# A change to a kernel

A Trainium2 kernel in Tile. Each change is traced through the code before it is run; then its result is given, and at the end why.

## The inputs

From the reference program:

~~~python
D_MODEL = 1024
BATCH = 1
SEQ = 2048
DEPTH = 1
ATTN_HEADS = 4
ATTN_HEAD_DIM = 64
ATTN_V_DIM = 2 * ATTN_HEAD_DIM
ATTN_WIDTH = ATTN_HEADS * ATTN_V_DIM
QK_COLS = ATTN_HEADS * 2 * ATTN_HEAD_DIM
Q_BLOCK = 128
CONV_CHANNELS = D_MODEL // 2
CONV_WIDTH = 31
N_BRANCHES = 2
IN_COLS = 2 * QK_COLS + ATTN_WIDTH + 2 * CONV_CHANNELS + N_BRANCHES * D_MODEL
N_GROUPS = 4
EXPERTS_PER_GROUP = 8
N_EXPERTS = N_GROUPS * EXPERTS_PER_GROUP
EXPERT_FF = D_MODEL // 2
TOP_K = 2
MOE_BLOCK = 128
PLE_DIM = 256
EPS = 1e-6
kernel_name = "hybrid_diffattn_conformer_hmoe_block"
~~~

The reference program's inputs, by name, type and shape:

~~~text
x: float32 [1, 2048, 1024]
p: float32 [1, 1, 2048, 256]
norm_mix: float32 [1, 1024]
w_in: float32 [1, 1024, 4608]
b_conv_in: float32 [1, 1024]
b_gate: float32 [1, 2048]
q_norm: float32 [1, 2, 64]
k_norm: float32 [1, 2, 64]
lambda_q1: float32 [1, 64]
lambda_k1: float32 [1, 64]
lambda_q2: float32 [1, 64]
lambda_k2: float32 [1, 64]
subln: float32 [1, 128]
w_attn_out: float32 [1, 512, 1024]
conv_w: float32 [1, 31, 512]
conv_b: float32 [1, 512]
conv_ln_g: float32 [1, 512]
conv_ln_b: float32 [1, 512]
w_conv_out: float32 [1, 512, 1024]
b_conv_out: float32 [1, 1024]
w_o: float32 [1, 1024, 1024]
norm_ffn: float32 [1, 1024]
w_router_group: float32 [1, 1024, 4]
b_router_group: float32 [1, 4]
w_router_expert: float32 [1, 1024, 32]
b_router_expert: float32 [1, 32]
w1: float32 [1, 32, 1024, 512]
w3: float32 [1, 32, 1024, 512]
w2: float32 [1, 32, 512, 1024]
norm_ple: float32 [1, 1024]
w_ple_gate: float32 [1, 1024, 1024]
b_ple_gate: float32 [1, 1024]
w_ple_proj: float32 [1, 256, 1024]
~~~

## The kernel

This version passes the check below. Parts that the changes do not touch are left out, as marked.

~~~python
import math
from contextlib import ExitStack
import numpy as np
import concourse.bass as bass
import concourse.tile as tile
from concourse import mybir
F32 = mybir.dt.float32
F32R = mybir.dt.float32r
BF16 = mybir.dt.bfloat16
I32 = mybir.dt.int32
AF = mybir.ActivationFunctionType
ALU = mybir.AluOpType
AX = mybir.AxisListType
PSUM = bass.MemoryType.PSUM
DRAM = bass.MemoryType.DRAM
P = 128
S = 2048
D = 1024
NT = S // P
NK = D // P
H = 4
HD = 64
C = 512
CW = 31
EPS = 1e-6
LAM_INIT = 0.8 - 0.6 * math.exp(0.0)
NE = 32
NG = 4
EPG = 8
FF = 512
HALF = 1024
HT = HALF // P
NBLK = S // P
GATES_LATE = 12
PR_BUFS = 11
# ... lines 36 to 45 stand in the diff
FULL, PART = P, FEW
PLAN = [[FULL, FULL], [FULL, FULL, PART]] + [[FULL, FULL]] * 3 + [[FULL, PART]] * 11 + [[FULL]] * 9 + [[PART]] * 7
SLOTS = [PLAN[s // 2 if s % 2 == 0 else NE - 1 - s // 2] for s in range(NE)]
ATTN_PSUM = (4, 1, 2, 1)
COMMON = 2
GATE_LO = "gpsimd"
AT_ENG = "scalar"
LATE_FIRST = 0
LEAD = (2, 200)
UNIT_US = 1.25
PV = {}
_o = 0
for _n, _w in (
    ("g_mix", 8), ("b_ca", 4), ("b_cg", 4), ("b_gate", 16), ("qg", 1), ("kg", 1), ("subln", 1),
    ("conv_w", 4 * CW), ("conv_b", 4), ("ln_g", 4), ("ln_b", 4), ("b_co", 8), ("g_ffn", 8),
):
    PV[_n] = (_o, _o + _w)
    _o += _w
NPV = _o
def f32(ap):
    return ap.bitcast(F32)
def halves(x):
    return [x[:, :1024], x[:, 1024:]]
class K:
    def __init__(self, tc, A, out, stop=None):
        self.tc, self.nc, self.A, self.out = tc, tc.nc, A, out
        self.stop = stop
    def split(self, hi, lo, x, lo_eng=None):
        nc = self.nc
        nc.scalar.activation(hi, x, AF.Copy)
        (lo_eng or nc.vector).tensor_tensor(lo, x, f32(hi), ALU.subtract)
    def mm3(self, ps, lh, ll, rh, rl, start, stop):
        nc = self.nc
        nc.tensor.matmul(ps, lh, rh, start=start, stop=False)
        nc.tensor.matmul(ps, lh, rl, start=False, stop=False)
        nc.tensor.matmul(ps, ll, rh, start=False, stop=stop)
# ... lines 82 to 84 left out
    def build(self):
        tc, nc = self.tc, self.nc
        with ExitStack() as ctx:
            cp = ctx.enter_context(tc.tile_pool(name="const", bufs=1, reuse_waits="tile"))
            self.dr = ctx.enter_context(tc.tile_pool(name="scratch", bufs=1, space=DRAM, reuse_waits="tile"))
# ... lines 90 to 98 left out
            self.HD = dr.tile([S, D], F32, name="HD")
            self.T = dr.tile([S + PADS, D], F32, name="T")
            self.PJ = dr.tile([S // 2, D], F32, name="PJ")
            self.Y = dr.tile([2 * (S + PADS), D], F32, name="Y")
            self.ctx = ctx
            self.CT = dr.tile([4, P, S], F32, name="CT")
            with ExitStack() as uctx:
                self.up = uctx.enter_context(tc.tile_pool(name="u", bufs=1, reuse_waits="tile"))
# ... lines 107 to 112 left out
    def keep(self):
        cp = self.ctx.enter_context(self.tc.tile_pool(name="keep", bufs=1, reuse_waits="tile"))
        self.gl = cp.tile([P, NT, NG], F32, name="gl")
        self.nc.vector.memset(self.base, 0.0)
        self.dst = cp.tile([P, NBLK * NE], I32, name="dst")
        self.idx = cp.tile([P, NBLK * NE], I32, name="idx")
        self.slots = cp.tile([1, 3, NE], I32, name="slots")
        self.over = cp.tile([1, 1], I32, name="over")
        self.xp = self.ctx.enter_context(self.tc.tile_pool(name="xp", bufs=2, reuse_waits="tile"))
# ... lines 122 to 157 left out
    def rstd(self, pool, ss, shape, n, tag, bufs=None):
# ... lines 159 to 163 left out
    def mix(self):
        tc, nc, A = self.tc, self.nc, self.A
        with ExitStack() as ctx:
            sp = ctx.enter_context(tc.tile_pool(name="sp", bufs=2, reuse_waits="tile"))
            cvp = ctx.enter_context(tc.tile_pool(name="cv", bufs=1, reuse_waits="tile"))
            wp = ctx.enter_context(tc.tile_pool(name="w", bufs=4, reuse_waits="tile"))
            px = ctx.enter_context(tc.tile_pool(name="px", bufs=4, space=PSUM, reuse_waits="tile"))
            pp = ctx.enter_context(tc.tile_pool(name="pp", bufs=4, space=PSUM, reuse_waits="tile"))
# ... lines 172 to 175 left out
            def gate_weights(j):
                tiles = [wp.tile([P, 4, 384], dt, name=n, tag=n, bufs=b) for n, dt, b in (("wraw", F32, 2), ("wh", F32R, 4), ("wl", F32R, 4))]
                return self.gate_weights(j, [t.rearrange("p a b -> p (a b)")[:, :1024] for t in tiles])
            def weights(src, cols, parts=(0, 1), lo_eng=None):
                hs, ls = [], []
                for q in parts:
                    raw = wp.tile([P, 4, 384], F32, name="wraw", tag="wraw", bufs=2)[:, :, :cols]
                    nc.sync.dma_start(raw, src[q])
                    wh = wp.tile([P, 4, 384], F32R, name="wh", tag="wh")[:, :, :cols]
                    wl = wp.tile([P, 4, 384], F32R, name="wl", tag="wl")[:, :, :cols]
                    self.split(wh, wl, raw, lo_eng)
                    hs += [wh[:, i, :] for i in range(4)]
                    ls += [wl[:, i, :] for i in range(4)]
                return hs, ls
            steps = [("u", 0, 0), ("u", 0, 1)]
            for hf in range(2):
# ... lines 192 to 194 left out
                if hf == 0:
                    last = [[("gate", hf, j, (n,)) for j in range(ng - 3, ng)] for n in range(2)]
                    gates = gates[:-3] + last[0] + [("u", 1, 0)] + last[1] + [("u", 1, 1)]
# ... lines 198 to 203 left out
            held = {}
            def fetch(st):
                kind, hf, j, _ = st
                if st[:3] not in held:
# ... lines 208 to 211 left out
                    held[st[:3]] = w
                return held[st[:3]]
            u, nu, w, self.taps, self.todo = None, ([[] for _ in range(NK)], [[] for _ in range(NK)]), None, [], []
            for i, st in enumerate(steps):
                if st[0] == "u":
                    raw, also = None, ()
                    if i == 0:
                        co = cvp.tile([P, 4, HALF], F32, name="co", tag="co")
                        raw = [co[:, q, :].rearrange("p (k t) -> p k t", k=2) for q in range(4)]
# ... lines 221 to 223 left out
                    got = self.mix_u(st[1] * HALF, st[2], raw, also)
# ... lines 225 to 232 left out
                if kind == "conv" and j == 0:
                    u, nu = nu, ([[] for _ in range(NK)], [[] for _ in range(NK)])
# ... lines 235 to 238 left out
                nxt = [x for x in steps[i + 1 : i + 3] if x[0] != "u"]
                nw = fetch(nxt[0]) if nxt else None
# ... lines 241 to 255 left out
    def lam(self):
# ... lines 257 to 261 left out
        nc.vector.tensor_reduce(lam2, pr, AX.X, ALU.add)
# ... lines 263 to 267 left out
    def tick(self, us):
# ... lines 269 to 272 left out
        for _, f in due:
# ... lines 274 to 281 left out
    def mix_u(self, t0, n, raw=None, also=()):
# ... lines 283 to 285 left out
        src = A["xT"].rearrange("(k p) t -> p k t", p=P)
        ss = sp.tile([P, 4], F32, name="ss", tag="ss")
        for t in range(4):
            xt = sp.tile([P, D], F32, name="xt", tag=("qk", "vt")[t % 2])
            nc.sync.dma_start(xt, A["x"][a + t * P : a + (t + 1) * P, :])
            nc.scalar.activation(xt, xt, AF.Square, accum_out=ss[:, t : t + 1])
# ... lines 292 to 294 left out
        for i in range(4):
            if also and i % 2 == 0:
                also[1 + i // 2]()
            x = raw[i] if raw else sp.tile([P, 2, 512], F32, name="xT", tag=("qk", "vt")[i % 2])
            nc.sync.dma_start(x, src[:, 2 * i : 2 * i + 2, a : a + 512])
            xs += [x[:, j, :] for j in range(2)]
        r = self.rstd(sp, ss, [P, 4], D, "u")
        R = px.tile([P, 512], F32, name="R", tag="px")
        for t in range(4):
            nc.tensor.transpose(R[:, t * P : (t + 1) * P], r[:, t : t + 1].to_broadcast([P, P]), self.ident)
        for k, x in enumerate(xs):
            nc.vector.scalar_tensor_tensor(x, x, self.pv("g_mix", k), R, ALU.mult, ALU.mult)
            self.split(uh[k], ul[k], x, nc.gpsimd if k % U_POOL[0] == U_POOL[1] else nc.vector)
        return uh, ul
    def channel_major(self, w, u, c, n):
        ps = self.pp.tile([P, 512], F32, name="ps", tag="ps")
        cs = slice(c * P, (c + 1) * P)
        for k in range(NK):
            self.mm3(ps, w[0][k][:, cs], w[1][k][:, cs], u[0][k][n], u[1][k][n], k == 0, k == NK - 1)
# ... lines 314 to 341 left out
    def gate_weights(self, j, tiles, lo_eng=None):
        raw, wh, wl = tiles
        self.nc.sync.dma_start(raw, self.A["wg"][j])
        self.split(wh, wl, raw, lo_eng)
        return [[x[:, k * P : (k + 1) * P] for k in range(NK)] for x in (wh, wl)]
# ... lines 347 to 354 left out
    def mix_head(self, h, t0, w, u):
        nc, sp, px = self.nc, self.sp, self.px
        (wh, wl), (uh, ul) = w, u
        for g in range(2):
# ... lines 359 to 361 left out
            for i in range(4):
                ps = self.pp.tile([P, 512], F32, name="ps", tag="ps")[:, :384]
                ts = slice(i * P, (i + 1) * P)
                for k in range(NK):
                    self.mm3(ps, uh[k][g][:, ts], ul[k][g][:, ts], wh[k], wl[k], k == 0, k == NK - 1)
                self.tick(3.9)
                nc.scalar.copy(qk[:, i, :], ps[:, :256])
                sq = sp.tile([P, 256], F32, name="sq", tag="sq")
                nc.scalar.activation(sq, ps[:, :256], AF.Square)
                nc.vector.tensor_reduce(ss[:, i, :], sq.rearrange("p (s d) -> p s d", d=HD), AX.X, ALU.add)
# ... lines 372 to 400 left out
    def mix_ln(self, co, t0, n):
        nc, gp, px = self.nc, self.gp, self.px
        c = [co[:, j, n * 512 : (n + 1) * 512] for j in range(4)]
        def total(parts):
            acc = gp.tile([P, 512], F32, name="lnacc", tag="lnacc", bufs=2)
            nc.gpsimd.tensor_tensor(acc, parts(0), parts(1), ALU.add)
            for j in (2, 3):
                nc.gpsimd.tensor_tensor(acc, acc, parts(j), ALU.add)
            return acc
# ... lines 410 to 413 left out
        def centre():
# ... lines 415 to 420 left out
            sq = total(square)
# ... lines 422 to 428 left out
        sums = total(lambda j: c[j])
        self.after(LN_AFTER[0] + n * 5, centre)
    def attn(self):
        tc, nc = self.tc, self.nc
        with ExitStack() as ctx:
            kp = ctx.enter_context(tc.tile_pool(name="kv", bufs=2, reuse_waits="tile"))
            sp = ctx.enter_context(tc.tile_pool(name="asp", bufs=2, reuse_waits="tile"))
            self.pS = ctx.enter_context(tc.tile_pool(name="pS", bufs=ATTN_PSUM[0], space=PSUM, reuse_waits="tile"))
            self.pO = ctx.enter_context(tc.tile_pool(name="pO", bufs=ATTN_PSUM[1], space=PSUM, reuse_waits="tile"))
            self.pT = ctx.enter_context(tc.tile_pool(name="pT", bufs=ATTN_PSUM[2], space=PSUM, reuse_waits="tile"))
            self.pp = ctx.enter_context(tc.tile_pool(name="pG", bufs=ATTN_PSUM[3], space=PSUM, reuse_waits="tile"))
# ... lines 440 to 445 left out
            groups = [(h, g) for h in range(H) for g in range(NT // 2)]
            def probs(h, g):
# ... lines 448 to 457 left out
                for l, src in enumerate((self.QH, self.QL)):
                    v = f32(src[h, :, g * 256 : (g + 1) * 256]).rearrange("(m d) s -> d m s", m=2)
# ... lines 460 to 466 left out
            for n, hg in enumerate(groups):
                with ExitStack() as lead:
                    if n < LEAD[0]:
                        lead.enter_context(tc.high_priority(LEAD[1]))
# ... lines 471 to 474 left out
                if n:
                    with ExitStack() as lead:
                        if n <= LEAD[0]:
                            lead.enter_context(tc.high_priority(LEAD[1]))
                        self.attn_out(*last)
                last = pr
            self.attn_out(*last)
# ... lines 482 to 485 left out
    def attn_probs(self, h, g, Qt, Kt):
# ... lines 487 to 493 left out
        for qi in range(2):
# ... lines 495 to 497 left out
            pr = [sp.tile([P, 2, 512], F32, name="pr", tag="pr", bufs=PR_BUFS) for _ in ws]
            for m in range(2):
# ... lines 500 to 505 left out
                for c, w in enumerate(ws):
                    n = max(w, 256)
                    last = c == nch - 1
# ... lines 509 to 512 left out
                    nc.tensor.matmul(sc[:, :n], Qt[:, 2 * m + 1, qs], ks, start=False, stop=not last)
                    if last:
                        nc.tensor.matmul(sc[:, w - P : w], self.identb, self.maskb, start=False, stop=True)
                    nc.vector.tensor_reduce(nm[:, qi, m, c : c + 1], sc[:, :w], AX.X, ALU.max, negate=True)
                    if not common[m]:
                        exps([c], nm[:, qi, m, c : c + 1])
                if common[m]:
                    t = nm[:, qi, m, 0:1]
                    if nch > 1:
                        t = top[:, qi, m : m + 1]
                        nc.vector.tensor_reduce(t, nm[:, qi, m, :nch], AX.X, ALU.min)
# ... lines 524 to 528 left out
        if not common[1]:
            a, fv = nm[:, :, 1, :nch], s[:, :, :nch]
            nc.vector.tensor_reduce(top[:, :, 1], a, AX.X, ALU.min)
# ... lines 532 to 534 left out
        if nch > 1:
            nc.vector.tensor_reduce(tot, sums[:, :, :, :nch], AX.X, ALU.add)
# ... lines 537 to 550 left out
    def attn_out(self, h, g, prs, Vt):
# ... lines 552 to 554 left out
        for b in range(g + 1):
            tp = self.pT.tile([P, 2, 256], F32, name="tp", tag="tp")
            for j in range(2):
                for qi in range(2):
                    kt = 2 * b + j
                    src = prs[qi][kt // 4][0][:, 0, kt % 4 * P : (kt % 4 + 1) * P] if kt <= 2 * g + qi else self.zero
                    nc.tensor.transpose(tp[:, j, qi * P : (qi + 1) * P], src, self.ident)
            ah = sp.tile([P, 2, 256], F32R, name="ah", tag="ah")
            al = sp.tile([P, 2, 256], F32R, name="al", tag="al")
            self.split(ah, al, tp)
            for j in range(2):
                kt = 2 * b + j
                self.mm3(out, Vt[:, kt, 0, :], Vt[:, kt, 1, :], ah[:, j, :], al[:, j, :], kt == 0, kt == 2 * g + 1)
        o = sp.tile([P, 256], F32, name="o", tag="o")
        nc.scalar.copy(o, out)
# ... lines 570 to 575 left out
    def merge(self):
        tc, nc, A = self.tc, self.nc, self.A
        with ExitStack() as ctx:
            mp = ctx.enter_context(tc.tile_pool(name="mm", bufs=1, reuse_waits="tile"))
            self.wp = ctx.enter_context(tc.tile_pool(name="mw", bufs=MERGE_W[1], reuse_waits="tile"))
            self.raws = MERGE_W[0]
            sp = ctx.enter_context(tc.tile_pool(name="msp", bufs=2, reuse_waits="tile"))
            pp = ctx.enter_context(tc.tile_pool(name="mpp", bufs=3, space=PSUM, reuse_waits="tile"))
            px = ctx.enter_context(tc.tile_pool(name="mpx", bufs=2, space=PSUM, reuse_waits="tile"))
            pr = ctx.enter_context(tc.tile_pool(name="mpr", bufs=1, space=PSUM, reuse_waits="tile"))
# ... lines 586 to 591 left out
            def load(j, q):
# ... lines 593 to 601 left out
            def branch(src, q, tag):
                hi = mp.tile([P, 2048], F32R, name=tag + "h", tag=tag + "h").rearrange("p (j c) -> p j c", j=4)
                lo = mp.tile([P, 2048], F32R, name=tag + "l", tag=tag + "l").rearrange("p (j c) -> p j c", j=4)
                for j in range(4):
                    raw = sp.tile([P, 512], F32, name="braw", tag="braw", bufs=3)
                    nc.sync.dma_start(raw, src[j, :, q * 512 : (q + 1) * 512])
                    if tag == "ba":
                        R = px.tile([P, 512], F32, name="aR", tag="tps")
                        for i in range(4):
                            t = q * 4 + i
                            nc.tensor.transpose(R[:, i * P : (i + 1) * P], r[:, j, t : t + 1].to_broadcast([P, P]), self.ident)
                        nc.vector.scalar_tensor_tensor(raw, raw, sub8, R, ALU.mult, ALU.mult)
                    self.split(hi[:, j, :], lo[:, j, :], raw)
                return hi, lo
            def constants():
                self.gffn = sp.tile([P, D], F32, name="gffn", bufs=1)
# ... lines 618 to 625 left out
                for k in range(NK):
                    nc.sync.dma_start(self.T[S:, k * P : (k + 1) * P], self.zero[:PADS, :])
# ... lines 628 to 633 left out
            for q in range(4):
# ... lines 635 to 637 left out
                ga = load(0, q)
                for j in range(NK):
                    fetch()
                    if j + 1 < NK:
                        nga = load(j + 1, q)
                    if q == 0 and j == 1:
                        constants()
                    if j == 4:
                        hq = mp.tile([P, 4, D], F32, name="hq", tag="hq")
# ... lines 647 to 650 left out
                    wh, wl = (x.rearrange("p (m k c) -> p m k c", m=2, k=4) for x in ready.pop(0))
                    gate = nc.scalar.activation(ga, ga, AF.Sigmoid)
                    y = []
                    for m in range(2):
                        ps = pp.tile([P, 512], F32, name="mps", tag="mps")
                        for k in range(4):
                            self.mm3(ps, wh[:, m, k, :], wl[:, m, k, :], br[m][0][:, k, :], br[m][1][:, k, :], k == 0, k == 3)
# ... lines 658 to 661 left out
                    self.split(mh[:, j, :], ml[:, j, :], ga[:, 0, :])
# ... lines 663 to 665 left out
                for cc in range(4):
                    fetch()
                    fetch()
                    w = [tuple(x.rearrange("p (k c) -> p k c", k=4) for x in ready.pop(0)) for _ in range(2)]
                    for t in range(4):
                        ps = pp.tile([P, 512], F32, name="mps", tag="mps")[:, :256]
                        ts = slice(t * P, (t + 1) * P)
                        for k in range(NK):
                            wh, wl = w[k // 4]
                            self.mm3(ps, mh[:, k, ts], ml[:, k, ts], wh[:, k % 4, :], wl[:, k % 4, :], k == 0, k == NK - 1)
# ... lines 676 to 685 left out
            for _ in range(4):
# ... lines 687 to 699 left out
    def logits(self, cc, t, hq, lp):
# ... lines 701 to 706 left out
        nc.scalar.copy(hT, ps)
        def products():
            for i in range(4):
                k = cc * 2 + i % 2
                first, last = cc == 0 and t == 0 and i == 0, cc == 3 and t == 2 and i == 3
                nc.tensor.matmul(lp[:, t + i // 2, :], hT[:, i * P : (i + 1) * P], self.wr[:, k, :], start=first, stop=last)
        self.todo.append([1, products])
    def merge_tail(self, q, hq, ss, lp):
        nc, sp = self.nc, self.sp
        tot = sp.tile([P, 4], F32, name="htot", tag="htot")
        nc.vector.tensor_reduce(tot, ss, AX.X, ALU.add)
        r = self.rstd(sp, tot, [P, 4], D, "h")
# ... lines 719 to 721 left out
        for t in range(4):
            a = q * 512 + t * P
            tt = sp.tile([P, D], F32, name="tt", tag="tt")
            nc.scalar.activation(tt, hq[:, t, :], AF.Copy, scale=r[:, t : t + 1])
            nc.gpsimd.tensor_tensor(tt, tt, self.gffn, ALU.mult)
            nc.gpsimd.dma_start(self.T[a : a + P, :], tt)
        nc.gpsimd.dma_start(self.HD[q * 512 : (q + 1) * 512, :].rearrange("(t p) d -> p t d", p=P), hq)
        self.route(q, L)
    def route(self, q, L):
# ... lines 731 to 733 left out
        def new(*shape, dt=F32):
# ... lines 735 to 739 left out
        def first(vals, top, k):
            c, o, i = new(4, k), new(4, k), new(4)
# ... lines 742 to 744 left out
            V.tensor_reduce(i, c, AX.X, ALU.min)
# ... lines 746 to 749 left out
        V.tensor_reduce(gmax, gl, AX.X, ALU.max)
        og = first(gl, gmax, NG)
        V.tensor_tensor(self.gl[:, q * 4 : q * 4 + 4, :], gl, bc(gmax, (4, NG), 2), ALU.subtract)
        es, ev, ev2 = new(4, NG, EPG), new(4, EPG), new(4, EPG)
        V.tensor_tensor(es, el, bc(og, (4, NG, EPG), 3), ALU.mult)
        V.tensor_reduce(ev, es.rearrange("p t g e -> p t e g"), AX.X, ALU.add)
        V.tensor_reduce(m1, ev, AX.X, ALU.max)
        o1 = first(ev, m1, EPG)
        V.scalar_tensor_tensor(ev2, o1, -1e30, ev, ALU.mult, ALU.add)
        V.tensor_reduce(m2, ev2, AX.X, ALU.max)
        o2 = first(ev2, m2, EPG)
        E = []
        for o in (o1, o2):
            e = new(4, NG, EPG)
            V.tensor_tensor(e, bc(og, (4, NG, EPG), 3), bc(o, (4, NG, EPG), 2), ALU.mult)
            E.append(e.rearrange("p t g e -> p t (g e)"))
        Sb = new(4, NE, dt=BF16)
# ... lines 767 to 772 left out
        code = new(4, NE)
# ... lines 774 to 776 left out
        ck = new(4, 2)
        for k in range(2):
            tmp = new(4, NE)
            V.tensor_tensor(tmp, E[k], code, ALU.mult)
            V.tensor_reduce(ck[:, :, k], tmp, AX.X, ALU.add)
        ci, mi, bi, mf, bf = (new(4, 2, dt=dt) for dt in (I32, I32, I32, F32, F32))
# ... lines 783 to 797 left out
    def pick(self):
# ... lines 799 to 802 left out
        def new(name, *shape, dt=F32):
# ... lines 804 to 806 left out
        vals, tmp = new("vals", 3), new("tmp", NE)
        V.tensor_copy(vals[:, 0:1], me)
        V.tensor_tensor(tmp, self.base, own32, ALU.mult)
        V.tensor_reduce(vals[:, 1:2], tmp, AX.X, ALU.add)
        row, mine, rank, slot, half = new("row", NE), new("mine", 1), new("rank", 1), new("slot", 1), new("half", 1)
# ... lines 812 to 814 left out
        V.tensor_reduce(mine, tmp, AX.X, ALU.add)
        V.tensor_scalar(tmp, row, mine, None, ALU.is_lt)
        V.tensor_reduce(rank, tmp, AX.X, ALU.add)
# ... lines 818 to 821 left out
        own, bd = new("own", NE), new("bd", 4, NE)
        V.tensor_scalar(own, self.iota[:, :NE], slot, None, ALU.is_equal)
        V.tensor_tensor(bd, own.unsqueeze(1).to_broadcast([P, 4, NE]), diag.rearrange("p (j s) -> p j s", j=4), ALU.mult)
        nb = new("nb", 1, dt=I32)
# ... lines 826 to 839 left out
        V.scalar_tensor_tensor(self.dst, dp, 2.0 * S, free, ALU.add, ALU.add)
        V.tensor_single_scalar(self.idx, self.dst, 1, ALU.arith_shift_right)
# ... lines 842 to 845 left out
        caps, again, over = new("caps", NE), new("again", NE), new("over", 1)
        for e in range(NE):
            V.memset(caps[:1, e : e + 1], float(sum(SLOTS[e])))
        V.tensor_tensor(again[:1], vp[:1, 1, :], caps[:1], ALU.is_gt)
        V.tensor_tensor(again[:1], again[:1], vp[:1, 2, :], ALU.mult)
        V.tensor_copy(self.slots[:, 2, :], again[:1])
        V.tensor_reduce(over[:1], again[:1], AX.X, ALU.max)
        V.tensor_copy(self.over, over[:1])
    def projected(self, t, pt, w, pool, tag, o):
        for n in range(2):
            ps = pool.tile([P, 512], F32, name="pps", tag=tag)
            for k in range(2):
                a = t % 4 * 256 + k * P
                (ph, pl), (wh, wl) = pt[t % 8 // 4], w[k]
                ks, ns = slice(a, a + P), slice(n * 512, (n + 1) * 512)
                self.mm3(ps, ph[:, ks], pl[:, ks], wh[:, ns], wl[:, ns], k == 0, k == 1)
            self.nc.scalar.copy(o[:, n * 512 : (n + 1) * 512], ps)
    def project(self, parts):
        for t, tag in zip(range(0, 8, 2), ("bch", "bcl") * 2):
            o = self.mp.tile([P, 2, D], F32, name="pj", tag=tag)
            for i in range(2):
                self.projected(t + i, parts[2:], parts[:2], self.pp, "mps", o[:, i, :])
            self.nc.gpsimd.dma_start(self.PJ[t * P : (t + 2) * P, :].rearrange("(i p) d -> p i d", p=P), o)
    def moe(self):
        tc, nc, A = self.tc, self.nc, self.A
        ET = mybir.EngineType
        ctx = self.ctx
# ... lines 873 to 881 stand in the diff
        self.last = W
        pe, dve, pulled = 0.0, 0.0, 0
        def pull(after=None):
            nonlocal pulled, dve
            e, c = pulled // 12, pulled % 12
            if c == 0:
                W[e] = []
                if e == NE:
                    src[:] = halves(A["wpp"]) + halves(A["pT"][1]) + [A["wpg"][c, i] for c in range(2) for i in range(4)]
                elif e:
                    i = nc.values_load(self.slots[0:1, 0, e : e + 1], engines=[ET.SP], min_val=0, max_val=NE - 1)
                    src[:] = [A["we"][bass.ds(i, 1), c] for c in range(12)]
                else:
                    src[:] = [A["we"][0, c] for c in range(12)]
            W[e].append(self.unit(src[c], None, after))
            pulled += 1
            dve = max(dve, pe) + UNIT_US
        def did(us):
            nonlocal pe
            pe += us
            while dve <= pe and pulled < 12 * NE + 12 and (pulled < MOE_W[1] or pulled - MOE_W[1] in last):
                pull()
        def small(us):
            nonlocal dve
            dve = max(dve, pe) + us
        class Job:
# ... lines 908 to 914 stand in the diff
                j.x = self.xp.tile([P, D], F32, name="xs", tag="xs")[j.R]
                self.gather(col(self.idx, j.e, j.b)[j.R], j.x)
        def X(j):
            if j is None or j.done:
                return
            j.done = True
            j.xt = self.turned(j.x, j.few)
            rows(j.k + 2)
            small(0.64 if j.few else 1.28)
            did(0.5 if j.few else 0.87)
        def U(j, f, g):
            while pulled <= 12 * j.e + 4 * f + 2 * g + 1:
# ... lines 927 to 976 stand in the diff
            groups += new
        for j, x in zip(jobs, self.first):
            j.x = x
        self.ctx.enter_context(tc.manual_schedule(engines={ET.SP}))
        with tc.manual_schedule(engines=set(self.engines)):
            X(jobs[0])
            X(jobs[1])
            for _ in range(EARLY):
# ... lines 985 to 1033 stand in the diff
    def rest(self):
        tc, nc, A, engines = self.tc, self.nc, self.A, self.engines
# ... lines 1036 to 1042 stand in the diff
                nc.sync.dma_start(raw, src)
                self.split(hi, lo, raw)
                return hi, lo
            with tc.For_i(0, NE, 1) as e:
                n = nc.values_load(self.slots[0:1, 2, bass.ds(e, 1)], engines=engines, min_val=0, max_val=NBLK)
                with tc.If(n > 0):
                    i = nc.values_load(self.slots[0:1, 0, bass.ds(e, 1)], engines=[ET.SP], min_val=0, max_val=NE - 1)
                    with tc.For_i(0, n, 1) as b:
                        x = self.ep.tile([P, D], F32, name="g", tag="y")
                        self.gather(self.column(self.idx, b * NE + e, "ix"), x)
                        xt = self.turned(x, False)
                        yd = [self.ed.tile([P, 512], F32, name="yd", tag="ed") for _ in range(2)]
                        for f in range(2):
                            u = self.eu.tile([P, 512], F32, name="ups", tag="eu")
                            for c in range(4):
                                self.products({4 * f + c: unit(A["we"][bass.ds(i, 1), 4 * f + c])}, xt, f, u, c, None)
                            ht = self.turn(self.gated(u, False), False)
                            for k in range(2):
                                wk = unit(A["we"][bass.ds(i, 1), 8 + 2 * f + k])
                                for m in range(2):
                                    ms = slice(m * 512, (m + 1) * 512)
                                    self.mm3(yd[m], ht[:, k, :], ht[:, 2 + k, :], wk[0][:, ms], wk[1][:, ms], f + k == 0, f + k == 2)
                        y = self.ep.tile([P, D], F32, name="y", tag="y")
                        for m in range(2):
                            nc.scalar.copy(y[:, m * 512 : (m + 1) * 512], yd[m])
                        self.scatter(y, self.column(self.dst, b * NE + e, "dx"), slice(0, P))
    def scatter(self, y, dst, R):
        self.nc.gpsimd.indirect_dma_start(
            out=self.Y[:, :], out_offset=bass.IndirectOffsetOnAxis(ap=dst[R], axis=0), in_=y[R], in_offset=None
        )
    def column(self, t, b, tag):
        c = self.ep.tile([P, 1], I32, name=tag, tag=tag)
        self.nc.gpsimd.tensor_copy(c, t[:, bass.ds(b, 1)])
# ... lines 1076 to 1088 stand in the diff
            xs = self.xp.tile([P, D], F32, name="xs", tag="xs")
        self.gathered = self.nc.gpsimd.indirect_dma_start(
            out=xs, out_offset=None, in_=self.T[:, :], in_offset=bass.IndirectOffsetOnAxis(ap=idx, axis=0)
        )
        return xs
    def turned(self, x, few):
        nc = self.nc
        n, groups = (FEW, 1) if few else (P, 2)
        into = self.ep.tile([P, NK, 2 * n], F32R, name="xt", tag="fx" if few else "xt", bufs=1 if few else 2)
        each = NK // groups
        for g in range(groups):
            ps = self.et.tile([P, 512], F32, name="tps", tag="et")
            for k in range(each):
                c = g * each + k
                nc.tensor.transpose(ps[:, k * n : (k + 1) * n], x[:, c * P : (c + 1) * P], self.ident[:n, :n])
            s = slice(g * each, (g + 1) * each)
            self.split(into[:, s, :n], into[:, s, n:], ps.rearrange("p (k c) -> p k c", k=each))
        return into
    def both(self, ps, x, w, start, stop):
        if start:
            self.nc.tensor.matmul(ps, x, w[0], start=True, stop=False)
        self.nc.tensor.matmul(ps[:FEW], x[:, :FEW], w[1], start=False, stop=False)
        if not start:
            self.nc.tensor.matmul(ps, x, w[0], start=False, stop=stop)
    def total(self, into, ps):
        self.nc.scalar.copy(into, ps[FEW:])
        self.nc.vector.tensor_tensor(into, into, ps[:FEW], ALU.add)
    def products(self, w, xt, f, ps, g, i):
        for k in range(4 * g, 4 * g + 4) if i is not None else (2 * g, 2 * g + 1):
            wk = [x[:, k % 2 * 512 : (k % 2 + 1) * 512] for x in w[4 * f + k // 2]]
            if i != 1:
                self.nc.tensor.matmul(ps, xt[:, k, :P], wk[0], start=k == 0, stop=False)
                self.nc.tensor.matmul(ps, xt[:, k, :P], wk[1], start=False, stop=False)
            if i != 0:
                self.nc.tensor.matmul(ps, xt[:, k, P:], wk[0], start=False, stop=k == NK - 1)
    def products_few(self, w, xt, f, ps, g):
        for k in range(4 * g, 4 * g + 4):
            wk = [x[:, k % 2 * 512 : (k % 2 + 1) * 512] for x in w[4 * f + k // 2]]
            self.both(ps, xt[:, k, :], wk, k == 0, k == NK - 1)
    def gated(self, ps, few):
        nc, hd, R = self.nc, self.ep.tile([P, 256], F32, name="hd", tag="hd"), slice(0, FEW if few else P)
        if few:
            t = self.ep.tile([P, 512], F32, name="ft", tag="ft", bufs=1)[R]
            self.total(t, ps)
            ps = t
        nc.scalar.activation(hd[R], ps[:, :256], AF.Silu)
        nc.vector.tensor_tensor(hd[R], hd[R], ps[:, 256:], ALU.mult)
        return hd
    def turn(self, hd, few):
        n = FEW if few else P
        ht = self.ep.tile([P, 4, P], F32R, name="hh", tag="hh", bufs=3)
        ps = self.et.tile([P, 512], F32, name="hps", tag="et")[:, : 2 * n]
        for k in range(2):
            self.nc.tensor.transpose(ps[:, k * n : (k + 1) * n], hd[:n, k * P : (k + 1) * P], self.ident[:n, :n])
# ... lines 1143 to 1156 stand in the diff
        e = self.ep.tile([P, NT, NG + 1], F32, name="we", tag="we", bufs=1)
        den, e2 = self.ep.tile([P, NT], F32, name="den", tag="den", bufs=1), e[:, :, NG]
        m1, m2 = (self.tops[:, i, :] for i in range(1, 3))
        V.tensor_copy(e[:, :, :NG], self.gl)
        V.tensor_tensor(e2, m2, m1, ALU.subtract)
        nc.scalar.activation(e, e, AF.Exp)
        V.tensor_reduce(den, e[:, :, :NG], AX.X, ALU.add)
        V.scalar_tensor_tensor(self.wt[:, :, 1], e2, 1.0, den, ALU.add, ALU.mult)
        V.reciprocal(self.wt[:, :, 0], self.wt[:, :, 1])
        V.tensor_tensor(self.wt[:, :, 1], e2, self.wt[:, :, 0], ALU.mult)
    def ple(self):
# ... lines 1168 to 1175 stand in the diff
        order = [*range(8, NT), *range(8)]
        pj, h2, xt = {}, {}, {}
        def projection(i):
# ... lines 1179 to 1185 stand in the diff
                self.projected(t, pt, wpp, self.ed, "ed", pj[t])
        def combined(i):
            if i >= NT:
                return
            t = order[i]
            a = t * P
# ... lines 1192 to 1198 stand in the diff
            ss = ep.tile([P, 1], F32, name="pss", tag="pss")
            nc.scalar.activation(hn, h, AF.Square, accum_out=ss)
            r = self.rstd(ep, ss, [P, 1], D, "p")
            nc.vector.scalar_tensor_tensor(hn, h, r, gb[0], ALU.mult, ALU.mult)
            xt[t] = self.turned(hn, False)
        for i in range(AHEAD):
            projection(i)
        combined(0)
        for i, t in enumerate(order):
            x = xt[t]
            sg = self.xp.tile([P, D], F32, name="psg", tag="xs")
            for c in range(2):
                ps = self.eu.tile([P, 512], F32, name="gps", tag="eu")
                for k in range(NK):
                    wh, wl = (x[:, k % 2 * 512 : (k % 2 + 1) * 512] for x in wg[c][k // 2])
                    self.mm3(ps, x[:, k, :P], x[:, k, P:], wh, wl, k == 0, k == NK - 1)
                cs = slice(c * 512, (c + 1) * 512)
                nc.vector.tensor_tensor(sg[:, cs], ps, gb[1][:, cs], ALU.add)
                nc.scalar.activation(sg[:, cs], sg[:, cs], AF.Sigmoid)
                if c == 0:
                    combined(i + 1)
            projection(i + AHEAD)
            nc.vector.tensor_tensor(sg, sg, pj[t], ALU.mult)
            nc.gpsimd.tensor_tensor(sg, sg, h2[t], ALU.add)
            nc.scalar.dma_start(self.out[t * P : (t + 1) * P, :], sg)
def layout(inputs):
# ... lines 1225 to 1230 left out
    def pc(v):
        return v.reshape(-1, P).T
# ... lines 1233 to 1246 left out
    out = {
# ... lines 1248 to 1254 left out
        "we": np.concatenate([
            w13.transpose(0, 5, 2, 4, 3, 1, 6).reshape(NE, 8, P, 1024), a["w2"].reshape(NE, 4, P, D),
        ], 1),
        "wpg": a["w_ple_gate"].reshape(4, 2, P, 2, 512).transpose(3, 0, 2, 1, 4).reshape(2, 4, P, 1024),
        "wpp": a["w_ple_proj"].reshape(2, P, D).transpose(1, 0, 2).reshape(P, 2 * D),
# ... lines 1260 to 1266 left out
        "x": x, "xT": f(x.T), "pv": f(pv), "cst": f(cst),
        "wqkv": np.stack([cols((h * P, P), (512 + h * P, P), (1024 + h * P, P)) for h in range(H)]),
        "wc": np.stack([cols((1536 + j * P, P), (2048 + j * P, P)) for j in range(4)]),
        "wg": a["w_in"][:, 2560:].reshape(NK, P, 16, P).transpose(2, 1, 0, 3).reshape(16, P, D),
# ... lines 1271 to 1276 left out
def kernel(**inputs):
# ... lines 1278 to 1281 left out
    A = {k[3:]: nc.dram_tensor(k, v.shape, mybir.dt.from_np(v.dtype), kind="ExternalInput").ap() for k, v in arrays.items()}
    out = nc.dram_tensor("out", (S, D), F32, kind="ExternalOutput").ap()
# ... lines 1284 to 1286 left out
    return r.results[0]["out"].reshape(1, S, D)
~~~

## The check

Each version is built for the chip and then run in the instruction-level simulator with its race detector on. The run must end, and the outputs must be finite and agree with the reference within bounds. A version can fail by a data race, a semaphore race, a deadlock, NaN or inf, wrong values, a read of memory that it has not written, or a refusal by the build. The simulator fills memory that was never written with NaN and refuses most reads of bytes that still belong to an earlier tile. Tile gives a tile its slot at its first write; tiles of one tag take their slots in the order in which the code first writes them, while other ready work may be reordered; a deadlock over slots is found when the kernel is built. The race detector takes semaphore waits and drains, with what follows from them, as order. Queue order serves between TensorE's matmuls and transposes, except in the row-tile case below; on another engine it does not order a compute instruction's write after an earlier compute instruction's read, whatever the distance. It also counts as data races, when nothing orders them, two engines on one PSUM bank and 32-partition quadrant, reads included; two matmuls from different row tiles of one tiling mode into one bank and quadrant; and two Pool instructions in which different Q7 cores both read or both write the same 16 partitions, the cores being counted from each operand's start partition. A wait on an engine's compute instruction covers its earlier compute instructions. Most reads of SBUF or PSUM bytes last written under another tensor's name are refused, padding included.

## Change 1, to the kernel above

~~~diff
--- before.py
+++ after.py
@@ -36,10 +36,10 @@
 QK_AFTER = 10
 LN_AFTER = (4, 9)
 LOGITS_AFTER = 2
-MERGE_W = (2, 5)
-AHEAD = 6
+MERGE_W = (7, 5)
+AHEAD = 5
 EARLY = 4
-MOE_W = (9, 14)
+MOE_W = (20, 17)
 PADS = 64
 U_POOL = (2, 1)
 FEW = 64
@@ -873,9 +873,9 @@
         self.wp = ctx.enter_context(tc.tile_pool(name="ew", bufs=MOE_W[1], reuse_waits="tile"))
         self.raws = MOE_W[0]
         self.ep = ctx.enter_context(tc.tile_pool(name="ep", bufs=2, reuse_waits="tile"))
-        self.eu = ctx.enter_context(tc.tile_pool(name="eu", bufs=2, space=PSUM, reuse_waits="tile"))
+        self.eu = ctx.enter_context(tc.tile_pool(name="eu", bufs=3, space=PSUM, reuse_waits="tile"))
         self.et = ctx.enter_context(tc.tile_pool(name="et", bufs=2, space=PSUM, reuse_waits="tile"))
-        self.ed = ctx.enter_context(tc.tile_pool(name="ed", bufs=4, space=PSUM, reuse_waits="tile"))
+        self.ed = ctx.enter_context(tc.tile_pool(name="ed", bufs=3, space=PSUM, reuse_waits="tile"))
         self.engines = [ET.PE, ET.Activation, ET.DVE, ET.Pool, ET.SP]
         col = lambda t, e, b: t[:, b * NE + e : b * NE + e + 1]
         W, src, last = {}, [], {}
@@ -908,7 +908,7 @@
             def __init__(j, k, e, b, few, ends):
                 j.k, j.e, j.b, j.few, j.ends = k, e, b, few, ends
                 j.R = slice(0, FEW if few else P)
-                j.done = False
+                j.done, j.x, j.u, j.h, j.ht, j.yd = False, None, {}, {}, {}, {}
         def rows(k):
             if k < len(jobs) and jobs[k].x is None:
                 j = jobs[k]
@@ -927,50 +927,49 @@
                 pull()
             w = W[j.e]
             if g == 0:
-                j.u = self.eu.tile([P, 512], F32, name="ups", tag="eu")
+                j.u[f] = self.eu.tile([P, 512], F32, name="ups", tag="eu")
             if j.few:
-                self.products_few(w, j.xt, f, j.u, g)
+                self.products_few(w, j.xt, f, j.u[f], g)
             else:
                 for i in range(2):
-                    self.products(w, j.xt, f, j.u, g, i)
+                    self.products(w, j.xt, f, j.u[f], g, i)
             if j.ends:
                 for c in range(2):
                     last[12 * j.e + 4 * f + 2 * g + c] = True
             if g == 1:
-                j.h = self.gated(j.u, j.few)
+                j.h[f] = self.gated(j.u[f], j.few)
                 small(1.1 if j.few else 0.4)
             did(1.82 if j.few else 2.72)
-        def T(j):
-            j.ht = self.turn(j.h, j.few)
+        def T(j, f):
+            j.ht[f] = self.turn(j.h[f], j.few)
             small(0.4)
             did(0.2)
-        def DN(j, f):
+        def DN(j, f, n):
             while pulled <= 12 * j.e + 8 + 2 * f + 1:
                 pull()
             if f == 0:
-                j.yd = [self.ed.tile([P, 512], F32, name="yd", tag="ed") for _ in range(2)]
-            y = self.ep.tile([P, D], F32, name="y", tag="y") if f else None
-            for n in range(2):
-                self.down(W[j.e], j.yd, f, n, j.ht, j.few)
-                if f:
-                    yn = y[j.R, n * 512 : (n + 1) * 512]
-                    if j.few:
-                        self.total(yn, j.yd[n])
-                        small(0.68)
-                    else:
-                        nc.scalar.copy(yn, j.yd[n])
-                if n and j.ends:
-                    for c in range(2):
-                        last[12 * j.e + 8 + 2 * f + c] = True
-                did(0.91 if j.few else 1.36)
+                j.yd[n] = self.ed.tile([P, 512], F32, name="yd", tag="ed")
+            self.down(W[j.e], j.yd[n], f, j.ht[f], j.few, n)
+            if f and n == 0:
+                j.y = self.ep.tile([P, D], F32, name="y", tag="y")
             if f:
-                self.scatter(y, col(self.dst, j.e, j.b), j.R)
+                yn = j.y[j.R, n * 512 : (n + 1) * 512]
+                if j.few:
+                    self.total(yn, j.yd[n])
+                    small(0.68)
+                else:
+                    nc.scalar.copy(yn, j.yd[n])
+            if n and j.ends:
+                for c in range(2):
+                    last[12 * j.e + 8 + 2 * f + c] = True
+            did(0.91 if j.few else 1.36)
+            if f and n:
+                self.scatter(j.y, col(self.dst, j.e, j.b), j.R)
         jobs, groups = [], []
         for e, plan in enumerate(SLOTS):
             new = []
             for b, n in enumerate(plan):
                 new.append(Job(len(jobs), e, b, n == PART, False))
-                new[-1].x = None
                 jobs.append(new[-1])
             new = [new[:2], new[2:]] if len(new) > 2 else [new]
             new[-1][-1].ends = True
@@ -985,49 +984,55 @@
                 pull()
             for _ in range(EARLY, 12):
                 pull(self.gathered)
-            held = lambda: None
+            held = []
+            def release(n=1):
+                for f in held[:n]:
+                    f()
+                del held[:n]
             for i, g in enumerate(groups):
-                nxt = groups[i + 1][0] if i + 1 < len(groups) else None
+                nxt = groups[i + 1] if i + 1 < len(groups) else [None]
                 a = g[0]
-                X(a)
+                for j in g:
+                    X(j)
                 U(a, 0, 0)
-                held()
-                held = lambda: None
+                release()
                 if len(g) == 2:
                     b = g[1]
-                    X(b)
+                    U(b, 0, 0)
+                    release()
                     U(a, 0, 1)
-                    U(b, 0, 0)
-                    T(a)
-                    a0 = a.ht
                     U(b, 0, 1)
                     U(a, 1, 0)
-                    T(b)
-                    b0 = b.ht
+                    T(a, 0)
+                    U(b, 1, 0)
+                    T(b, 0)
                     U(a, 1, 1)
-                    a.ht = a0
-                    DN(a, 0)
-                    U(b, 1, 0)
-                    T(a)
                     U(b, 1, 1)
-                    b.ht = b0
-                    DN(b, 0)
-                    X(nxt)
-                    T(b)
-                    DN(a, 1)
-                    DN(b, 1)
+                    DN(a, 0, 0)
+                    T(a, 1)
+                    DN(b, 0, 0)
+                    X(nxt[0])
+                    T(b, 1)
+                    DN(a, 1, 0)
+                    DN(a, 0, 1)
+                    DN(b, 1, 0)
+                    DN(b, 0, 1)
+                    DN(a, 1, 1)
+                    DN(b, 1, 1)
                 else:
                     U(a, 0, 1)
-                    if nxt and not (a.few and nxt.few):
-                        X(nxt)
+                    release()
+                    if nxt[0] and not (a.few and nxt[0].few):
+                        X(nxt[0])
                     U(a, 1, 0)
-                    T(a)
+                    T(a, 0)
                     U(a, 1, 1)
-                    DN(a, 0)
-                    X(nxt)
-                    T(a)
-                    held = lambda a=a: DN(a, 1)
-            held()
+                    DN(a, 0, 0)
+                    DN(a, 0, 1)
+                    for j in nxt:
+                        X(j)
+                    held = [lambda a=a: T(a, 1), lambda a=a: (DN(a, 1, 0), DN(a, 1, 1))]
+            release(2)
             while pulled < 12 * NE + 12:
                 pull()
             self.rest()
@@ -1036,7 +1041,7 @@
         ET = mybir.EngineType
         some = nc.values_load(self.over[0:1, 0:1], engines=engines, min_val=0, max_val=NBLK)
         with tc.If(some > 0):
-            raw = self.wp.tile([P, 1024], F32, name="eraw", tag="eraw", bufs=self.raws)
+            raw = self.ep.tile([P, D], F32, name="eraw", tag="y")
             both = self.ep.tile([P, NK, 2 * P], F32R, name="rw", tag="xt").rearrange("p a b -> p (a b)")
             hi, lo = halves(both)
             def unit(src):
@@ -1076,13 +1081,12 @@
         return c
     def unit(self, src, lo_eng=None, after=None):
         nc = self.nc
-        raw = self.wp.tile([P, 1024], F32, name="eraw", tag="eraw", bufs=self.raws)
-        load = nc.sync.dma_start(raw, src)
+        wl = self.wp.tile([P, 1024], F32R, name="ewl", tag="ewl", bufs=self.raws)
+        load = nc.sync.dma_start(f32(wl), src)
         if after:
             self.wait(load, after)
         wh = self.wp.tile([P, 1024], F32R, name="ewh", tag="ewh")
-        wl = self.wp.tile([P, 1024], F32R, name="ewl", tag="ewl")
-        self.split(wh, wl, raw, lo_eng)
+        self.split(wh, wl, f32(wl), lo_eng)
         return wh, wl
     def gather(self, idx, xs=None):
         if xs is None:
@@ -1143,14 +1147,14 @@
         hi, lo = (ht[:, :2, :FEW], ht[:, :2, FEW:]) if few else (ht[:, :2], ht[:, 2:])
         self.split(hi, lo, ps.rearrange("p (k c) -> p k c", k=2))
         return ht
-    def down(self, w, yd, f, n, ht, few):
+    def down(self, w, yd, f, ht, few, n):
         for k in range(2):
             wk = [x[:, n * 512 : (n + 1) * 512] for x in w[8 + 2 * f + k]]
             start, stop = f == 0 and k == 0, f == 1 and k == 1
             if few:
-                self.both(yd[n], ht[:, k, :], wk, start, stop)
+                self.both(yd, ht[:, k, :], wk, start, stop)
             else:
-                self.mm3(yd[n], ht[:, k, :], ht[:, 2 + k, :], *wk, start, stop)
+                self.mm3(yd, ht[:, k, :], ht[:, 2 + k, :], *wk, start, stop)
     def weights(self):
         nc = self.nc
         V = nc.vector
@@ -1168,8 +1172,8 @@
         nc, A, ep = self.nc, self.A, self.ep
         w = self.last[NE]
         wpp, pt, wg = w[:2], w[2:4], (w[4:8], w[8:])
-        big = lambda name, tag, **k: self.wp.tile([P, D], F32, name=name, tag=tag, **k)
-        gb = [big(f"gb{i}", "eraw", bufs=self.raws) for i in range(2)]
+        big = lambda name, tag: self.wp.tile([P, D], F32R, name=name, tag=tag, bufs=MOE_W[tag == "ewh"]).bitcast(F32)
+        gb = [big(f"gb{i}", "ewl") for i in range(2)]
         for i in range(2):
             nc.sync.dma_start(gb[i], A["gbple"][i])
         self.weights()
@@ -1179,7 +1183,7 @@
             if i >= NT:
                 return
             t = order[i]
-            pj[t] = big("pj", "eraw", bufs=self.raws)
+            pj[t] = big("pj", "ewl")
             if t < 8:
                 nc.sync.dma_start(pj[t], self.PJ[t * P : (t + 1) * P, :])
             else:
@@ -1192,7 +1196,7 @@
             h = h2[t] = big("h2", "ewh")
             nc.sync.dma_start(h, self.HD[a : a + P, :])
             for k in range(2):
-                ys = big("ys", "ewl")
+                ys = big("ys", "ewh")
                 nc.sync.dma_start(ys, self.Y[:, :].rearrange("(s k) d -> s k d", k=2)[a : a + P, k, :])
                 nc.vector.scalar_tensor_tensor(h, ys, self.wt[:, t, k : k + 1], h, ALU.mult, ALU.add)
             hn = ep.tile([P, D], F32, name="hn", tag="y")
~~~

### Trace

1. Hunks in order.
- Constants: MERGE_W (7,5), AHEAD 5, MOE_W (20,17).
- PSUM pools: `eu` 3, `et` 2, `ed` 3.
- `Job`: `x` starts as None, and `u`, `h`, `ht`, `yd` become dicts.
- `U`, `T`, `DN` are keyed by f and n. `yd` is allocated per n, and `y` at f=1, n=0.
- Group loop: pair order redone. A single group defers `T(a, 1)` and the two `DN(a, 1, n)`.
- `rest`: `raw` moves to `ep` tag "y".
- `unit`: the DMA lands in `f32(wl)`, and `split` runs in place.
- `down`: takes one bank.
- `ple`: `gb` and `pj` go to "ewl", `ys` to "ewh", all F32R tiles bitcast to F32.

2. Space. One [P,1024] tile is 4096 bytes per partition. MoE before: 9+14+14 = 37 tiles; after: 20+17 = 37. Merge before: 2+5+5 = 12; after: 7+5 = 12. PSUM is 3+2+3 = 8 banks. No growth.

3. In-place split. Does ACT read `f32(wl)` while DVE overwrites it? The subtract reads `f32(hi)`, which the activation writes, so DVE waits for ACT's completion. DVE reads and writes identical fp32 addresses in a two-source op. The Trainium skill, on VectorE perf modes, states that tensor_tensor has no two-port mode, so no half runs ahead. The final writer of `wl` is an F32R compute write, and the matmuls read that.

4. Weight slots. From p = 17 on, `did` pulls p only if `pulled - 17 in last`. For a pair, every `U(b,..)` follows the `U(a,..)` with the same f and g, and `DN(b,0,1)` and `DN(b,1,1)` follow a's, so `last` is set after both readers. A forced pull 12e+q takes the ewh slot of 12(e-1)+q-5: at q=1 that is unit 8 of e-2, at q=11 unit 6 of e-1. The deferred work touches units 10 and 11 of e-1, which no forced pull of e needs. The 20-slot ewl lies further back.

5. `held`. `release` deletes a slice, which does not rebind the name, and it sees the loop's current list. Single followed by single: U(0,0), old T, U(0,1), old DNs, then a new list. Before a pair, T goes after U(a,0,0) and the DNs after U(b,0,0). `release(2)` at the end empties it.

6. eu (3): a0, b0, a1, then b1 takes a0's bank, whose `gated` was issued in U(a,0,1). hd (2): a0, b0; U(a,1,1) comes after T(a,0) and U(b,1,1) after T(b,0). A deferred T precedes the next `gated`. Both rotations hold.

7. ed (3): a's n=0 bank, b's n=0 bank, then DN(a,0,1) takes the third. DN(b,0,1) needs a's first bank, copied out in DN(a,1,0). The next group's first bank is b's old n=0 bank, copied too. y (2): a and b, each scattered at n=1.

8. hh (3, `bufs=3`, unchanged). Order: T(a,0), T(b,0), DN(a,0,0), T(a,1), DN(b,0,0), X, T(b,1), DN(a,1,0), DN(a,0,1). At T(b,1) the three tiles a0, b0, a1 are all live: a0 is still to be read by DN(a,0,1), which comes later in the code. Is that a cycle? The blocked instruction is the ACT `activation(hi, ...)` of T(b,1), not a PE one: its transposes write an `et` bank, free after X's first split. PE then runs DN(a,1,0), whose `a.ht[1]` was split earlier, and DN(a,0,1), whose operands are a0 and the third ed bank, drained by the previous group. That frees a0; ACT resumes and PE next waits for b1 in DN(b,1,0). No cycle, provided PE can advance past the blocked ACT.

9. One way that could fail: if units 10 and 11 were pulled only at DN(a,1,0), their splits would sit behind the blocked ACT instruction while PE needs them before DN(a,0,1). Expert 0: 12 units are pulled before the loop. FULL+FULL: about 27 us of pe passes before T(b,1), room for far more than ten pulls at 1.25. FULL+PART: U gives 4*(2.72+1.82) = 18.2, with DN, T and X about 22; small() takes about 5.5, leaving 16.5, or 13 pulls even from a zero lead. The cap allows unit 11, since it needs 12(e-1)+6 in `last`. Alternating FULL+PART with PART costs dve about 43 against pe 41 per round, over three rounds after the FULL+FULL experts have built a lead. The estimate leaves room.

10. xt and fx. X order stays by job index. X(nxt[0]) in a pair comes after U(b,1,1), so a's slot is free. A single FULL with a FULL next uses both xt slots; PART after PART waits until U(a,1,1). `rows(j.k + 2)` gathers into the slot `turned` has just read.

11. `rest`. `raw` shares the two "y" slots with `x` and then `y`. `x` is last read by `turned`, before `y` is first written. `rw` with "xt" already has that shape. `[P, D]` matches.

12. `ple`. ewl: 12 held, 2 gb, and pj peaks at AHEAD+1 = 6, total 20 of 20. ewh: 12 held, two h2, leaving three for ys. `MOE_W[tag == "ewh"]` gives 17 and 20, matching `unit`. The views are bitcast to F32 for both write and read.

13. `down`: the call `(W[j.e], j.yd[n], f, j.ht[f], j.few, n)` matches the signature. Start is at f=0, k=0, in that n's own bank, so no start flag clears another group. Merge's fetch lines are left out; slot totals there do not fall for either remaining tag.

14. Weighing. No race or wrong read was found. The riskiest access is the fourth hh tile in T(b,1), met at the first pair. It is closed by DN(a,0,1) standing ahead of DN(b,1,0) on PE with nothing it needs behind the blocked split. The remaining risk is a slot deadlock at build, if the pull timing or the manual schedule is less free than this. Forecast: it passes.

Verdict before the run: it passes the check (chance of passing: 66 in 100).

### Result

The version deadlocked.

~~~text
DeadlockException: Deadlock detected!
Tile ewl_17127 (needed by I-17128, InstDMACopy from kernel.py::1085) is waiting for a slot of tag 'ewl' (without tag= or offset=, a tile's tag is its name) of pool 'ew' (bufs=20); all of that tag's slots are held by ewl_16692, ewl_16697, ewl_16734, ewl_16755, ewl_16775, ewl_16795, ewl_16813, ewl_16837, ewl_16863, ewl_16883, ewl_16895, ewl_16935, ewl_16965, ewl_16978, ewl_16990, ewl_17002, ewl_17017, ewl_17034, ewl_17062, ewl_17092.
Tile hh_16929 (needed by I-16933, InstActivation from kernel.py::75) is waiting for a slot of tag 'hh' (without tag= or offset=, a tile's tag is its name) of pool 'ep' (bufs=3); all of that tag's slots are held by hh_16818, hh_16842, hh_16900.
If the tiles on a line above must be live at the same time, raise bufs= for their tag or give some of them another tag.
  line 1288, in kernel: with tile.TileContext(nc) as tc:
~~~

## Trying a fix

The `hh` line is the root. `hh_16818`, `hh_16842` and `hh_16900` are a0, b0 and a1 of a FULL pair; `hh_16929` is b1, and `I-16933` is its ACT `activation` in `T(b, 1)`. All three slots are held, and `DN(a, 0, 1)`, the last reader of a0, now stands behind `DN(a, 1, 0)`. That job needs units 10 and 11. `ewl_16935` is pulled straight after `T(b, 1)`, likely unit 11, so its ACT split queues behind `I-16933` while PE needs it: a cycle. Step 9 described this and dismissed it on an estimated lead. The `ewl` line, `I-17128` with 20 slots full, follows from the halt. A repair must place the last read of a0 before `T(b, 1)`. Reordering does that without the SBUF of a fourth `hh` slot.

~~~diff
--- before.py
+++ after.py
@@ -1013,7 +1013,7 @@
                     DN(b, 0, 0)
                     X(nxt[0])
+                    DN(a, 0, 1)
                     T(b, 1)
                     DN(a, 1, 0)
-                    DN(a, 0, 1)
                     DN(b, 1, 0)
                     DN(b, 0, 1)
~~~

`DN(a, 0, 1)` needs only a0 and units 8 and 9, pulled by `DN(a, 0, 0)`, so a0 is free before b1 claims its slot, whatever the pull lead. The third `ed` bank was drained by the previous group, and b's second bank still follows a's copy in `DN(a, 1, 0)`. No pool grows. `last` still follows both readers. What remains is a fault that the build never reached, such as slots in `rest` or `ple`, or a bank race. Chance of passing: 80 in 100.

The patched version was refused by the build.

~~~text
DOES NOT COMPILE: [INTERNAL_ERROR] [NCC_INLA001] Unhandled exception with message: === BIR verification failed ===
Reason: Instruction output is consumed by FP32r matmult I-11642 but is not rounded to FP32r
Instruction: I-11558
Opcode: DMACopy
Instruction Source: (DMACopy: I-11558)Source Kernel "kernel:"File "kernel.py",line 1085
Output index: 0
Argument AP:
Access Pattern: [[1024,128],[1,1024]]
Offset: 0
Memory Location: {ewl_11557}@SB<0,117216>(128x4096)#Internal DebugInfo: <ewl_11557||[128, 1024]>
[cut]
~~~

### A second try, on top of the first

The slot deadlock is gone, so the first cause stands; the build now shows a second fault that it hid. The message is cut after its reason. `I-11558` is the DMACopy of line 1085, `load = nc.sync.dma_start(f32(wl), src)`, and it writes plain fp32 into location `ewl_11557`. FP32r matmult `I-11642` reads that location, and the verifier asks that what writes it be rounded to FP32r. The later subtract into `wl` does not clear the DMA. The in-place split in `unit` set this off. The DMA needs a location that no matmul reads, so `eraw` returns. Its slots must come out of the same 37 tiles: (9, 14) again, and (2, 5) in merge. With 14 slots `ewh` holds 12 units and two `h2`, so `ys` returns to `ewl`; `gb` and `pj` return to `eraw`.

~~~diff
--- before.py
+++ after.py
@@ -37,8 +37,8 @@
 LN_AFTER = (4, 9)
 LOGITS_AFTER = 2
-MERGE_W = (7, 5)
+MERGE_W = (2, 5)
 AHEAD = 5
 EARLY = 4
-MOE_W = (20, 17)
+MOE_W = (9, 14)
 PADS = 64
 U_POOL = (2, 1)
@@ -1082,10 +1082,11 @@
     def unit(self, src, lo_eng=None, after=None):
         nc = self.nc
-        wl = self.wp.tile([P, 1024], F32R, name="ewl", tag="ewl", bufs=self.raws)
-        load = nc.sync.dma_start(f32(wl), src)
+        raw = self.wp.tile([P, 1024], F32, name="eraw", tag="eraw", bufs=self.raws)
+        load = nc.sync.dma_start(raw, src)
         if after:
             self.wait(load, after)
         wh = self.wp.tile([P, 1024], F32R, name="ewh", tag="ewh")
-        self.split(wh, wl, f32(wl), lo_eng)
+        wl = self.wp.tile([P, 1024], F32R, name="ewl", tag="ewl")
+        self.split(wh, wl, raw, lo_eng)
         return wh, wl
     def gather(self, idx, xs=None):
@@ -1173,6 +1174,6 @@
         w = self.last[NE]
         wpp, pt, wg = w[:2], w[2:4], (w[4:8], w[8:])
-        big = lambda name, tag: self.wp.tile([P, D], F32R, name=name, tag=tag, bufs=MOE_W[tag == "ewh"]).bitcast(F32)
-        gb = [big(f"gb{i}", "ewl") for i in range(2)]
+        big = lambda name, tag, **k: self.wp.tile([P, D], F32, name=name, tag=tag, **k)
+        gb = [big(f"gb{i}", "eraw", bufs=self.raws) for i in range(2)]
         for i in range(2):
             nc.sync.dma_start(gb[i], A["gbple"][i])
@@ -1184,5 +1185,5 @@
                 return
             t = order[i]
-            pj[t] = big("pj", "ewl")
+            pj[t] = big("pj", "eraw", bufs=self.raws)
             if t < 8:
                 nc.sync.dma_start(pj[t], self.PJ[t * P : (t + 1) * P, :])
@@ -1197,5 +1198,5 @@
             nc.sync.dma_start(h, self.HD[a : a + P, :])
             for k in range(2):
-                ys = big("ys", "ewh")
+                ys = big("ys", "ewl")
                 nc.sync.dma_start(ys, self.Y[:, :].rearrange("(s k) d -> s k d", k=2)[a : a + P, k, :])
                 nc.vector.scalar_tensor_tensor(h, ys, self.wt[:, t, k : k + 1], h, ALU.mult, ALU.add)
~~~

No DMA then writes a location that a matmul reads, and 9 + 14 + 14 keeps the 37 tiles. `eraw` in `ple` peaks at 2 + 6 of 9, and `ewl` keeps two slots for `ys`. A forced pull of unit q now reuses unit q - 2 of the expert before, so q at most 3 never waits on deferred units 10 and 11. The new job order, the PSUM split and the `raw` in `rest` remain; a simulator fault behind the build is the risk. Chance of passing: 84 in 100.

The patched version passed the check.

The run confirms that the build now takes the program and that the simulator finds nothing further; the patched version was not run on a chip. The two patches cure both faults: the first by order alone, the second by a separate landing tile. They give up the in-place split and the slot counts that rested on it, while the new job order and PSUM split stay. "Its slots must come out of the same 37 tiles" is unproven: no printed total rules out more. "A repair must place the last read of a0 before `T(b, 1)`" is too strict: a fourth `hh` slot, or units 10 and 11 pulled before `T(b, 1)`, would also break that cycle. "No DMA then writes a location that a matmul reads" is too wide: the gathers write the tiles that the transposes in `turned` read as plain fp32. The verifier's complaint is about the tiles that FP32r matmults read, here the weights.

## Why change 1 failed

A queue in fixed order needs each slot it waits for to be freed by work that needs nothing queued behind the wait, and that stands behind no work on its own queue that does. The earlier kernel ran `DN(a, 0)` before its second `T(a)` and `DN(b, 0)` before its second `T(b)`, so three `hh` slots sufficed at any pull lead.

The second rule is the verifier's: a load from a kernel input that writes a location that an FP32r matmult consumes must be rounded to FP32r, even if a rounding write comes later. `eraw` had kept the plain load apart.

On a chip. The build stops while the instructions are being ordered, so no program exists and nothing reaches a chip.

The trace in hindsight. Step 8 reached the fourth `hh` tile, and step 9 asked the right question: are units 10 and 11 pulled before `T(b, 1)`? It answered by dividing elapsed time by 1.25. But `pull` does `dve = max(dve, pe) + UNIT_US`, which always puts `dve` above `pe`, so `while dve <= pe` gives at most one pull per `did`. Missed time is not made up. Step 14 is false for the same reason: `DN(a, 0, 1)` itself needs nothing behind the blocked split, but on PE it stands behind `DN(a, 1, 0)`, which needs unit 11.

Step 9 also took expert 0, which is preloaded, and FULL+PART, and it gave FULL+FULL only a total, 27 us. It never stepped `[FULL, FULL, PART]` after a PART, where the id gaps place the deadlock, likely at expert 2. There the forced loop of `U(a, 0, 0)` gives units 0 and 1, and only nine more came by `T(b, 1)`. The later PART job still needs all 12 units, which is likely why the `ewl` slots filled too. Step 4's claim that `last` is set after both readers holds even here: this pair's `ends` is False, and the PART job that follows sets `last` later still.

Step 3 asked whether the in-place split races and who writes `wl` last. Neither answer meets the verifier, which also objects to the DMA that writes first. The patched version needs neither the estimate nor that argument.

To carry over. When a reordered, manually scheduled loop lets one more tile of a tag live than it has slots, list what stands behind the blocked write on its engine and check that neither the releasing reader nor anything ahead of it on its own queue needs any of it. Step the prefetch counter through its `max` at every call, for each group shape, rather than dividing total time. When a tile is reused in place, check every writer of its location against what its readers demand, not the last writer alone.
